# A change to a kernel

A Trainium2 kernel in Tile. Each change is traced through the code before it is run; then its result is given, and at the end why.

## The reference

~~~python
import numpy as np
def setup_inputs():
    batch = 256
    channels = 256
    length = 4096
    return {
        "x": np.random.randn(batch, channels, length).astype(np.float32),
        "eps": np.float32(1e-5),
    }
def reference(x: np.ndarray, eps: np.float32) -> np.ndarray:
    mean = np.mean(x, axis=2, keepdims=True)
    var = np.var(x, axis=2, keepdims=True)
    return ((x - mean) / np.sqrt(var + eps)).astype(np.float32)
import numpy as _np_drawn
_drawn = setup_inputs
def setup_inputs():
    _np_drawn.random.seed(60284312)
    return _drawn()
~~~

## The kernel

This version passes the check below.

~~~python
from contextlib import ExitStack
import concourse.bass as bass
import concourse.tile as tile
from concourse import bass_utils, mybir
from concourse._compat import with_exitstack
@with_exitstack
def kernel_body(
    ctx: ExitStack,
    tc: tile.TileContext,
    x: bass.AP,
    eps: bass.AP,
    out: bass.AP,
):
    nc = tc.nc
    fp32 = mybir.dt.float32
    AX = mybir.AxisListType
    AF = mybir.ActivationFunctionType
    ALU = mybir.AluOpType
    P = 128
    K = 4
    BUFS = 3
    Q = 3072
    x_flat = x.flatten_outer_dims()
    out_flat = out.flatten_outer_dims()
    n, d = x_flat.shape
    assert n % (P * K) == 0 and d & (d - 1) == 0
    ntiles = n // (P * K)
    x_t = x_flat.rearrange("(t p k) d -> t p k d", p=P, k=K)
    out_t = out_flat.rearrange("(t p k) d -> t p k d", p=P, k=K)
    assert ntiles == 128
    half = K // 2
    pool = ctx.enter_context(tc.tile_pool(name="pool", bufs=1))
    psum = ctx.enter_context(tc.tile_pool(name="psum", bufs=1, space=bass.MemoryType.PSUM))
    eps_tile = pool.tile([P, 1], fp32)
    junk = psum.tile([P, d], fp32)
    X = [pool.tile([P, K, d], fp32, name=f"x{s}") for s in range(BUFS)]
    mean, ss, std, rstd, nbias = (
        [pool.tile([P, K], fp32, name=f"{name}{s}") for s in range(BUFS)]
        for name in ("mean", "ss", "std", "rstd", "nbias")
    )
    loaded = [nc.alloc_semaphore(f"loaded{s}") for s in range(BUFS + 1)]
    stored = [nc.alloc_semaphore(f"stored{s}") for s in range(BUFS + 1)]
    own_v = nc.alloc_semaphore("own_v")
    own_a = nc.alloc_semaphore("own_a")
    means = nc.alloc_semaphore("means")
    stds = nc.alloc_semaphore("stds")
    scaled = nc.alloc_semaphore("scaled")
    done = [nc.alloc_semaphore(f"done{s}") for s in range(BUFS + 1)]
    ready = nc.alloc_semaphore("ready")
    def take(engine, sem, count):
        engine.wait_ge(sem, count)
        engine.sem_clear(sem)
    V, A, S = nc.vector, nc.scalar, nc.sync
    def vector_tile(s, r0=0, k=K, ld=None, dn=None):
        x = X[s]
        ld = loaded[s] if ld is None else ld
        dn = done[s] if dn is None else dn
        own = 0
        def mine(instruction):
            nonlocal own
            own += 1
            return instruction.then_inc(own_v, 1)
        if ld:
            take(V, ld, 16)
        for r in range(r0, r0 + k):
            V.tensor_scalar(
                out=x[:, r, :], in0=x[:, r, :], scalar1=1.0 / d, scalar2=None, op0=ALU.mult, op1=ALU.add,
                accum_out=mean[s][:, r : r + 1],
            ).then_inc(means, 1)
        for b in range(r0, r0 + k, 2):
            c = slice(b, b + 2)
            final = b == r0 + k - 2
            if final:
                take(V, stds, (b - r0) // 2 + 1)
            else:
                V.wait_ge(stds, (b - r0) // 2 + 1)
            mine(V.reciprocal(out=rstd[s][:, c], in_=std[s][:, c]))
            V.wait_ge(own_v, own)
            mine(V.scalar_tensor_tensor(
                out=nbias[s][:, c], in0=mean[s][:, c], scalar=-1.0 / d, in1=rstd[s][:, c], op0=ALU.mult, op1=ALU.mult
            ))
            if final:
                take(V, own_v, own)
            else:
                V.wait_ge(own_v, own)
            if final:
                V.sem_inc(scaled, 1)
            for r in range(b, b + 2):
                c = slice(r, r + 1)
                f = slice(Q, d) if r == r0 + k - 1 else slice(0, d)
                V.tensor_scalar(
                    out=x[:, r, f], in0=x[:, r, f], scalar1=rstd[s][:, c], scalar2=nbias[s][:, c],
                    op0=ALU.mult, op1=ALU.add,
                ).then_inc(dn, 1)
    def scalar_tile(s, r0=0, k=K, ld=None, dn=None):
        x = X[s]
        dn = done[s] if dn is None else dn
        last = r0 + k - 1
        own = 0
        def mine(instruction):
            nonlocal own
            own += 1
            return instruction.then_inc(own_a, 1)
        for r in range(r0, last + 1):
            c = slice(r, r + 1)
            if own:
                A.wait_ge(own_a, own)
            if r == last:
                take(A, means, k)
            else:
                A.wait_ge(means, r - r0 + 1)
            mine(A.activation(
                out=junk, in_=x[:, r, :], func=AF.Square, bias=mean[s][:, c], scale=-float(d), accum_out=ss[s][:, c]
            ))
            if (r - r0) % 2:
                c = slice(r - 1, r + 1)
                if r == last:
                    take(A, own_a, own)
                else:
                    A.wait_ge(own_a, own)
                A.activation(
                    out=std[s][:, c], in_=ss[s][:, c], func=AF.Sqrt, bias=eps_tile, scale=1.0 / d**3
                ).then_inc(stds, 1)
        c = slice(last, last + 1)
        take(A, scaled, 1)
        A.activation(
            out=x[:, last, :Q], in_=x[:, last, :Q], func=AF.Identity, bias=nbias[s][:, c], scale=rstd[s][:, c]
        ).then_inc(dn, 1)
    def rows_of(ap, t):
        if isinstance(t, int):
            return ap[t]
        first, period, count, i = t
        ap = ap[first : first + period * (count - 1) + 1 : period]
        return ap[bass.ds(i, 1)].rearrange("o p k d -> p (o k) d")
    def store(s, t):
        take(S, done[s], K + 1)
        S.dma_start(out=rows_of(out_t, t), in_=X[s][:, :, :]).then_inc(stored[s], 16)
    def load(s, t, wait=True):
        if wait:
            take(S, stored[s], 16)
        S.dma_start(out=X[s][:, :, :], in_=rows_of(x_t, t)).then_inc(loaded[s], 16)
    def half_of(h):
        return slice(h * half, (h + 1) * half)
    def second(sems, s, h):
        return sems[BUFS] if h else sems[s]
    def store_half(s, t, h):
        r = half_of(h)
        take(S, second(done, s, h), half + 1)
        S.dma_start(out=out_t[t][:, r, :], in_=X[s][:, r, :]).then_inc(second(stored, s, h), 16)
    def halves(tile_fn, s, first):
        for h in range(2):
            ld = second(loaded, s, h) if first or h == 0 else False
            tile_fn(s, h * half, half, ld, second(done, s, h))
    last = ntiles - 1
    rounds = (ntiles - 5) // BUFS
    L0 = 2
    with tc.tile_critical():
        for h in range(2):
            r = half_of(h)
            S.dma_start(out=X[0][:, r, :], in_=x_t[0][:, r, :]).then_inc(second(loaded, 0, h), 16)
        load(1, 1, wait=False)
        store_half(0, 0, 0)
        store_half(0, 0, 1)
        load(2, 2, wait=False)
        store(1, 1)
        take(S, stored[BUFS], 16)
        load(0, 3)
        with S.Fori(0, rounds) as i:
            for t in range(L0, L0 + BUFS):
                store(t % BUFS, (t, BUFS, rounds, i))
                load((t + 2) % BUFS, (t + 2, BUFS, rounds, i))
        load(last % BUFS, last)
        store((last - 2) % BUFS, last - 2)
        store((last - 1) % BUFS, last - 1)
        store_half(last % BUFS, last, 0)
        store_half(last % BUFS, last, 1)
        for s in ((last - 2) % BUFS, (last - 1) % BUFS, last % BUFS, BUFS):
            take(S, stored[s], 16)
        V.memset(eps_tile, eps / d**2).then_inc(ready, 1)
        halves(vector_tile, 0, True)
        vector_tile(1)
        with V.Fori(0, rounds) as i:
            for j in range(BUFS):
                vector_tile((L0 + j) % BUFS)
        vector_tile((last - 2) % BUFS)
        vector_tile((last - 1) % BUFS)
        halves(vector_tile, last % BUFS, False)
        take(A, ready, 1)
        halves(scalar_tile, 0, True)
        scalar_tile(1)
        with A.Fori(0, rounds) as i:
            for j in range(BUFS):
                scalar_tile((L0 + j) % BUFS)
        scalar_tile((last - 2) % BUFS)
        scalar_tile((last - 1) % BUFS)
        halves(scalar_tile, last % BUFS, False)
_INS = ['x', 'eps']
_OUTS = [((256, 256, 4096), 'float32')]
_NUMBERS = {'eps': 9.999999747378752e-06}
def kernel(**inputs):
    import numpy as _np
    import concourse.bacc as _bacc
    import concourse.tile as _tile
    from concourse import mybir as _mybir
    from concourse.bass_utils import run_bass_kernel_spmd as _run
    nc = _bacc.Bacc("TRN2", target_bir_lowering=False, num_devices=1)
    arrays, args = {}, []
    for name in _INS:
        if name in _NUMBERS:
            args.append(_NUMBERS[name])
            continue
        a = _np.ascontiguousarray(inputs[name])
        if a.dtype.kind in "iu":
            a = a.astype(_np.int64)
        arrays[f"in_{name}_dram"] = a
        args.append(nc.dram_tensor(f"in_{name}_dram", a.shape, _mybir.dt.from_np(a.dtype), kind="ExternalInput").ap())
    for i, (shape, dtype) in enumerate(_OUTS):
        dt = _mybir.dt.from_np(_np.dtype(dtype))
        args.append(nc.dram_tensor(f"out_{i}_dram", shape, dt, kind="ExternalOutput").ap())
    with _tile.TileContext(nc) as tc:
        kernel_body(tc, *args)
    r = _run(nc, [arrays], core_ids=[0])
    got = tuple(r.results[0][f"out_{i}_dram"] for i in range(len(_OUTS)))
    return got[0]
~~~

## The check

Each version is built for the chip and then run in the instruction-level simulator with its race detector on. The run must end, and the outputs must be finite and agree with the reference within bounds. A version can fail by a data race, a semaphore race, a deadlock, NaN or inf, wrong values, a read of memory that it has not written, or a refusal by the build. The simulator fills memory that was never written with NaN and refuses most reads of bytes that still belong to an earlier tile. Tile gives a tile its slot at its first write; tiles of one tag take their slots in the order in which the code first writes them, while other ready work may be reordered; a deadlock over slots is found when the kernel is built.

## Change 1, to the kernel above

~~~diff
--- before.py
+++ after.py
@@ -47,13 +47,14 @@
     scaled = nc.alloc_semaphore("scaled")
     done = [nc.alloc_semaphore(f"done{s}") for s in range(BUFS + 1)]
     ready = nc.alloc_semaphore("ready")
+    go = [nc.alloc_semaphore(f"go{s}") for s in range(BUFS + 1)]
     def take(engine, sem, count):
         engine.wait_ge(sem, count)
         engine.sem_clear(sem)
-    V, A, S = nc.vector, nc.scalar, nc.sync
+    V, A, G = nc.vector, nc.scalar, nc.gpsimd
     def vector_tile(s, r0=0, k=K, ld=None, dn=None):
         x = X[s]
-        ld = loaded[s] if ld is None else ld
+        ld = go[s] if ld is None else ld
         dn = done[s] if dn is None else dn
         own = 0
         def mine(instruction):
@@ -61,7 +62,7 @@
             own += 1
             return instruction.then_inc(own_v, 1)
         if ld:
-            take(V, ld, 16)
+            take(V, ld, 1)
         for r in range(r0, r0 + k):
             V.tensor_scalar(
                 out=x[:, r, :], in0=x[:, r, :], scalar1=1.0 / d, scalar2=None, op0=ALU.mult, op1=ALU.add,
@@ -132,24 +133,32 @@
         first, period, count, i = t
         ap = ap[first : first + period * (count - 1) + 1 : period]
         return ap[bass.ds(i, 1)].rearrange("o p k d -> p (o k) d")
+    def settle(sem):
+        G.wait_ge(sem, 16)
+        G.inc_swdge_sem([sem], [16], mode="sub")
+    def issue(out, in_, sem):
+        G.dma_start(out=out, in_=in_, single_packet=True).then_inc(sem, 16)
     def store(s, t):
-        take(S, done[s], K + 1)
-        S.dma_start(out=rows_of(out_t, t), in_=X[s][:, :, :]).then_inc(stored[s], 16)
+        take(G, done[s], K + 1)
+        issue(rows_of(out_t, t), X[s][:, :, :], stored[s])
+    def landed(s):
+        settle(loaded[s])
+        G.sem_inc(go[s], 1)
     def load(s, t, wait=True):
         if wait:
-            take(S, stored[s], 16)
-        S.dma_start(out=X[s][:, :, :], in_=rows_of(x_t, t)).then_inc(loaded[s], 16)
+            settle(stored[s])
+        issue(X[s][:, :, :], rows_of(x_t, t), loaded[s])
     def half_of(h):
         return slice(h * half, (h + 1) * half)
     def second(sems, s, h):
         return sems[BUFS] if h else sems[s]
     def store_half(s, t, h):
         r = half_of(h)
-        take(S, second(done, s, h), half + 1)
-        S.dma_start(out=out_t[t][:, r, :], in_=X[s][:, r, :]).then_inc(second(stored, s, h), 16)
+        take(G, second(done, s, h), half + 1)
+        issue(out_t[t][:, r, :], X[s][:, r, :], second(stored, s, h))
     def halves(tile_fn, s, first):
         for h in range(2):
-            ld = second(loaded, s, h) if first or h == 0 else False
+            ld = second(go, s, h) if first or h == 0 else False
             tile_fn(s, h * half, half, ld, second(done, s, h))
     last = ntiles - 1
     rounds = (ntiles - 5) // BUFS
@@ -157,25 +166,31 @@
     with tc.tile_critical():
         for h in range(2):
             r = half_of(h)
-            S.dma_start(out=X[0][:, r, :], in_=x_t[0][:, r, :]).then_inc(second(loaded, 0, h), 16)
+            issue(X[0][:, r, :], x_t[0][:, r, :], second(loaded, 0, h))
         load(1, 1, wait=False)
+        landed(0)
+        landed(BUFS)
+        load(2, 2, wait=False)
         store_half(0, 0, 0)
+        landed(1)
         store_half(0, 0, 1)
-        load(2, 2, wait=False)
         store(1, 1)
-        take(S, stored[BUFS], 16)
+        settle(stored[BUFS])
         load(0, 3)
-        with S.Fori(0, rounds) as i:
+        landed(2)
+        with G.Fori(0, rounds) as i:
             for t in range(L0, L0 + BUFS):
                 store(t % BUFS, (t, BUFS, rounds, i))
                 load((t + 2) % BUFS, (t + 2, BUFS, rounds, i))
+                landed((t + 1) % BUFS)
         load(last % BUFS, last)
         store((last - 2) % BUFS, last - 2)
+        landed(last % BUFS)
         store((last - 1) % BUFS, last - 1)
         store_half(last % BUFS, last, 0)
         store_half(last % BUFS, last, 1)
         for s in ((last - 2) % BUFS, (last - 1) % BUFS, last % BUFS, BUFS):
-            take(S, stored[s], 16)
+            settle(stored[s])
         V.memset(eps_tile, eps / d**2).then_inc(ready, 1)
         halves(vector_tile, 0, True)
         vector_tile(1)
~~~

### Trace

1. The hunks, in order.
 - Setup: four semaphores `go[0..3]` are added. The queue name `S` (`nc.sync`) is replaced by `G` (`nc.gpsimd`).
 - `vector_tile`: the default load semaphore becomes `go[s]`, taken at 1 instead of `loaded[s]` at 16.
 - Helpers: `settle` waits for 16 and subtracts 16 with `inc_swdge_sem`. `issue` starts a DMA with `single_packet=True`. `landed(s)` settles `loaded[s]` and increments `go[s]`. `store`, `load` and `store_half` use them.
 - `halves`: picks `go` instead of `loaded`.
 - Prologue: the DMAs move to `G`, `landed(0)`, `landed(BUFS)`, `landed(1)` and `landed(2)` are added, and `load(2, 2)` moves ahead of both half stores.
 - Loop: `landed((t + 1) % BUFS)` follows each load.
 - Epilogue: `landed(last % BUFS)` is added between two stores, and the final takes become settles.

2. Constants. x has 65536 rows, P*K = 512, so `ntiles` = 128 and `last` = 127. `rounds` = (128 - 5) // 3 = 41, so the loop stores 123 tiles, 2 through 124. Slots are t % 3: tile 125 is in slot 2, tile 126 in slot 0, tile 127 in slot 1.

3. Legality of the new queue. DMA between DRAM and SBUF from gpsimd is the SWDGE path, with no cast and no transpose. X takes 3 * 64 KiB = 192 KiB per partition, unchanged, and the added semaphores use no SBUF. The Trainium skill's DMA page prefers packets of at most 4096 bytes and at most 64 descriptors; what `single_packet=True` does to a 64 KiB per partition transfer is not shown. The builder's treatment of `inc_swdge_sem(..., mode="sub")` is not shown either. Neither is taken as a fault.

4. Can a DMA be mistaken for landed? `settle` waits for the full 16 on one semaphore. The Trainium skill's DMA page says only the full 16 means all data landed, and advises one semaphore per in-flight slot. `loaded[0]` serves the first half of tile 0 and `loaded[3]` the second; later `loaded[0]` serves tile 3, issued after `landed(0)` has settled it. `stored[0]` serves half 0 of tile 0 and `stored[3]` half 1, and both are settled before `load(0, 3)` overwrites X[0]. No two outstanding transfers share a count there.

5. Can a `go[s]` increment meet the clear in `take(V, ld, 1)`? The next `landed(s)` follows a load into s, which follows a store of s, which takes `done[s]` at 5. Vector contributes its increments to `done[s]` only after its own `go[s]` clear, by program order on its queue. So the clear precedes the next increment. Closed by `take(G, done[s], K + 1)`.

6. Prologue by hand.
 - Loads of tile 0 (two halves) and tile 1 are issued. `landed(0)` sets `go[0]` = 1, `landed(BUFS)` sets `go[3]` = 1. `load(2, 2)` is issued into untouched X[2].
 - `store_half(0, 0, 0)` wants `done[0]` = 3: vector supplies 2 (row 0 and row 1's tail) and scalar 1. Met from `go[0]`.
 - `landed(1)` sets `go[1]` = 1. `store_half(0, 0, 1)` wants `done[3]` = 3, reachable from `go[3]`.
 - `store(1, 1)` wants `done[1]` = 5, 4 from vector and 1 from scalar; `go[1]` was given.
 - `settle(stored[3])`, then `load(0, 3)` settles `stored[0]`. `landed(2)` gives `go[2]` for tile 2.
 Tiles announced to vector: 0, 1, 2. No cycle so far.

7. Loop, first round (i = 0).
 - t = 2: store tile 2 from slot 2, load tile 4 into slot 1 after `stored[1]`, `landed(0)` announces tile 3.
 - t = 3: store tile 3 from slot 0, load tile 5 into slot 2, `landed(1)` announces tile 4.
 - t = 4: store tile 4 from slot 1, load tile 6 into slot 0, `landed(2)` announces tile 5.
 Each store of t follows the announcement of t, one step earlier. Each step announces t + 1 while loading t + 2, so the announcements trail the loads by one tile.

8. Middle round i = 20: stores 62, 63, 64; loads 64, 65, 66; announces 63, 64, 65. Tile 62 was announced in round 19. Consistent.

9. Last round i = 40: stores 122, 123, 124; loads 124, 125, 126; announces 123, 124, 125. After the loop, tile 126 is loaded or loading into slot 0, with `loaded[0]` heading to 16, and it is not announced. `go[0]` was last incremented for tile 123 and cleared by vector.

10. Epilogue on gpsimd.
 - `load(last % BUFS, last)` is `load(1, 127)`: settles `stored[1]` from tile 124, issues into X[1].
 - `store((last - 2) % BUFS, last - 2)` is slot 2, tile 125: `go[2]` was given in the last loop step, so `done[2]` reaches 5.
 - `landed(last % BUFS)` is `landed(1)`: settles tile 127's load and sets `go[1]` = 1.
 - `store((last - 1) % BUFS, last - 1)` is slot 0, tile 126: `take(G, done[0], 5)`.
 Question: who announced tile 126? A `landed(0)` would be needed. The epilogue prints only `landed(last % BUFS)`, which is slot 1.

11. Vector side. After its 41 rounds (tiles 2 to 124) it runs `vector_tile((last - 2) % BUFS)` on slot 2 for tile 125, then `vector_tile((last - 1) % BUFS)` on slot 0 with `take(V, go[0], 1)`. Its queue is in order, so the last halves on slot 1, whose `go[1]` is already 1, cannot pass it.

12. Could a surplus `go[0]` remain? Increments of `go[0]`: one for tile 0, then one per round for tiles 3, 6, ..., 123, which is 41; total 42. Takes: tile 0 half 0, 41 loop trips on slot 0, and tile 126; total 43. For comparison, `go[1]` gets 1 + 41 + 1 = 43 against takes for tile 1, 41 loop trips and tile 127 = 43. `go[2]` gets 1 + 41 = 42 against 41 loop trips plus tile 125 = 42. Only `go[0]` is one short.

13. Consequence. Vector waits for `go[0]` >= 1. Scalar waits for `means`, which vector increments only after that wait. Gpsimd waits for `done[0]` >= 5, which needs vector and scalar. The only remaining source of a `go[0]` increment would be gpsimd, and none is printed after this point. All three stop for ever.

14. Remaining place: the final settles cover slots 2, 0, 1 and 3, one per last store. They match in count but are never reached.

15. Weighing. The missing announcement of tile 126 holds on every schedule. The data and semaphore orders tested before it closed on full-count waits and on `done`. Unseen builder treatment of `single_packet` or of the subtracting instruction is the only thing that might come earlier. The forecast is a hang near the end of the run, at tile 126.

Verdict before the run: it deadlocks (chance of passing: 3 in 100).

### Result

The version deadlocked.

~~~text
DeadlockException: Deadlock detected!
simulate(): machine quiescent with 7 timeline(s) still parked — deadlock:
  The program has branches, so an instruction said to be still to come may never run.
  Core 0: DVE is stuck at I-325 (ISA, kernel.py:53): go0 (Sem118) is 0 and must be >= 1. Everything found on this core that adds to it has run; PL I-125 (IncSwdgeSem, kernel.py:138) is the last in program order.
  Core 0: SP is stuck at I-643 (EventSemaphore): Activation_sequencer_49 (Sem125) is 0 and must be >= 1. ACT I-555 (Drain, just after kernel.py:127) would add 1, but comes 30 instructions after I-507, where ACT is stuck.
  Core 0: PL is stuck at I-157 (ISA, kernel.py:53): done0 (Sem113) is 0 and must be >= 5. ACT I-525 (Activation, kernel.py:127) would add 1, but comes 12 instructions after I-507, where ACT is stuck; 4 more instructions would add to it.
  Core 0: PE is stuck at I-621 (EventSemaphore): barrier_Pool_Activation_PE_DVE_SP_release (Sem97) is 0 and must be >= 1. PL I-628 (EventSemaphore, just before kernel.py:235) would add 4, but comes 16 instructions after I-157, where PL is stuck; 1 more instruction would add to it.
  Core 0: ACT is stuck at I-507 (Activation, kernel.py:113): means (Sem110) is 0 and must be >= 1. DVE I-326 (TensorScalarPtr, kernel.py:67) would add 1, but comes 1 instruction after I-325, where DVE is stuck; 7 more instructions would add to it.
~~~

## Trying a fix

Steps 10 to 13 found this fault. DVE stuck on `go0` at 0 is the missing announcement of tile 126; PL on `done0` at 5 is its store, and ACT on `means` follows. A repair must supply one `landed` for slot 0 before that store.

~~~diff
--- before.py
+++ after.py
@@ -185,4 +185,5 @@
                 landed((t + 1) % BUFS)
         load(last % BUFS, last)
+        landed((last - 1) % BUFS)
         store((last - 2) % BUFS, last - 2)
         landed(last % BUFS)
~~~

The added call settles tile 126's load and brings `go[0]` to 43 increments against 43 takes. Its load follows the store of tile 123, whose `done[0]` count comes after vector's clear of `go[0]`, so the increment cannot meet that clear. The announcements now run 125, 126, 127. What remains is a fault in the last halves or the final settles, which the failed run never reached; their counts match. Chance of passing: 88 in 100.

The patched version passed the check.

The run confirms the repair: the last halves and the final settles, which the forecast left open, also passed; the patched version was not run on a chip. The patch cures the fault and keeps the whole change. It makes gpsimd wait for tile 126's load before it issues the store of tile 125, as the epilogue already waits for tile 127's load before the store of tile 126; a loop step, before its next store, waits only for the load of the tile that this store writes out. The call could also stand after that store, before the store of tile 126.

## Why change 1 failed

The deciding rule comes from the code: each take of `go[s]` needs one `landed(s)`, and a signal that trails the loads by one tile still owes one announcement when the loop ends. In the passing kernel above, vector took `loaded[s]` directly, so each load released its own consumer. A chip would hang too, because no instruction can satisfy the wait; not run there.

The trace in hindsight. The forecast was right, and steps 10 to 13 decided it.

One detail of step 5 is wrong: before tile 3 is loaded, slot 0 is stored by two half stores, which take `done[0]` and `done[3]` at 3, not `done[0]` at 5. Its conclusion stands, because vector supplies two of the three increments of `done[0]`, both after its `go[0]` clear.

Step 3 left open how the builder treats `single_packet=True` and `mode="sub"`. The deadlock shows that the build accepted both and that gpsimd reached the store of tile 126; the patched version carries both as well. Their behaviour on a chip is not run. The trace named no second fault.

To carry over. When a per-tile signal is added that trails the loads of a software-pipelined loop, list the tiles loaded and the tiles announced at the loop's exit, and count increments against takes per slot through the epilogue.
